# Rescheduling of the input projection, the state-table transposes and the first state products around the tile transposes

A Trainium2 kernel in raw Bass, reviewed for correctness before it was run.

## The reference

~~~python
import math
import jax, jax.numpy as jnp
from jax import lax
import numpy as np
D_MODEL = 1024
BATCH = 1
SEQ = 128
DEPTH = 1
DEC_BATCH = 1
DEC_SEQ = 1024
PAST_LEN = 128
GRID_W = 64
D_MIX = D_MODEL
D_POOL = D_MIX // 2
POOL_WINDOWS = (2, 4, 8, 16)
POOL_GROUP = D_POOL // len(POOL_WINDOWS)
D_SSM = D_MIX - D_POOL
SSM_P = 16
SSM_G = D_SSM // SSM_P
SSM_N = 64
D_FF = 4 * D_MODEL
EPS = 1e-6
kernel_name = "hybrid_pool_s5_dit_prefix_step"
F32 = jnp.float32
def _rmsnorm(x, g):
    xf = x.astype(F32)
    y = xf * lax.rsqrt(jnp.mean(xf * xf, axis=-1, keepdims=True) + EPS) * g.astype(F32)
    return y.astype(x.dtype)
def _adaln(cvec, w, b):
    m = jnp.dot(jax.nn.silu(cvec), w) + b
    return [t[:, None, :] for t in jnp.split(m, 6, axis=-1)]
def _bounds(n, w):
    t = jnp.arange(n)
    return jnp.clip(t - w // 2, 0, n), jnp.clip(t + w // 2, 0, n)
def _pool_mean_1d(u, w):
    n = u.shape[1]
    s = jnp.pad(jnp.cumsum(u, axis=1), ((0, 0), (1, 0), (0, 0)))
    lo, hi = _bounds(n, w)
    tot = jnp.take(s, hi, axis=1) - jnp.take(s, lo, axis=1)
    cnt = (hi - lo).astype(F32)[None, :, None]
    return tot / cnt
def _pool_mean_2d(u, w, rows):
    b, n, ch = u.shape
    g = u.reshape(b, rows, GRID_W, ch)
    s = jnp.cumsum(jnp.cumsum(g, axis=1), axis=2)
    s = jnp.pad(s, ((0, 0), (1, 0), (1, 0), (0, 0)))
    r0, r1 = _bounds(rows, w)
    c0, c1 = _bounds(GRID_W, w)
    def corner(r, c):
        return jnp.take(jnp.take(s, r, axis=1), c, axis=2)
    tot = corner(r1, c1) - corner(r0, c1) - corner(r1, c0) + corner(r0, c0)
    cnt = ((r1 - r0)[:, None] * (c1 - c0)[None, :]).astype(F32)[None, :, :, None]
    return (tot / cnt).reshape(b, n, ch)
def _pool_mixer(u, pool_w, pool_scale, rows):
    outs = []
    for gi, w in enumerate(POOL_WINDOWS):
        ug = u[..., gi * POOL_GROUP:(gi + 1) * POOL_GROUP].astype(F32)
        pm = _pool_mean_1d(ug, w) if rows is None else _pool_mean_2d(ug, w, rows)
        outs.append(jnp.einsum("blc,cd->bld", pm - ug, pool_w[gi].astype(F32)))
    out = jnp.concatenate(outs, axis=-1) * pool_scale.astype(F32)
    return out.astype(u.dtype)
def _discretize(a_re, a_im, log_dt, b_re, b_im):
    a = lax.complex(a_re.astype(F32), a_im.astype(F32))
    dt = jnp.exp(log_dt.astype(F32))[:, None]
    a_bar = jnp.exp(a * dt)
    bmat = lax.complex(b_re.astype(F32), b_im.astype(F32))
    b_bar = ((a_bar - 1.0) / a)[..., None] * bmat
    return a_bar, b_bar
def _combine(e1, e2):
    a1, b1 = e1
    a2, b2 = e2
    return a1 * a2, a2 * b1 + b2
def _ssm_mixer(u, p, h0):
    bsz, n, _ = u.shape
    ug = u.astype(F32).reshape(bsz, n, SSM_G, SSM_P)
    uc = ug.astype(jnp.complex64)
    y = p["ssm_d"].astype(F32) * ug
    finals = []
    for d in range(2):
        rev = d == 1
        a_bar, b_bar = _discretize(p["ssm_a_re"][d], p["ssm_a_im"][d], p["ssm_log_dt"][d],
                                   p["ssm_b_re"][d], p["ssm_b_im"][d])
        bu = jnp.einsum("gnp,blgp->blgn", b_bar, uc)
        if h0 is not None:
            bu = bu.at[:, -1 if rev else 0].add(a_bar * h0[d])
        _, h = lax.associative_scan(_combine, (jnp.broadcast_to(a_bar, bu.shape), bu),
                                    reverse=rev, axis=1)
        cmat = lax.complex(p["ssm_c_re"][d].astype(F32), p["ssm_c_im"][d].astype(F32))
        y = y + jnp.real(jnp.einsum("gpn,blgn->blgp", cmat, h))
        finals.append(h[:, 0] if rev else h[:, -1])
    y = jax.nn.gelu(y.reshape(bsz, n, D_SSM))
    out = y * jax.nn.sigmoid(jnp.dot(y, p["ssm_w_glu"].astype(F32)))
    return out.astype(u.dtype), finals
def _layer(x, cvec, p, rows, h0):
    sh1, sc1, g1, sh2, sc2, g2 = _adaln(cvec, p["w_ada"], p["b_ada"])
    h = _rmsnorm(x, p["norm_mix"]) * (1 + sc1) + sh1
    proj = jnp.dot(h, p["w_in"])
    pool_out = _pool_mixer(proj[..., :D_POOL], p["pool_w"], p["pool_scale"], rows)
    ssm_out, finals = _ssm_mixer(proj[..., D_POOL:], p, h0)
    mix = jnp.dot(jnp.concatenate([pool_out, ssm_out], axis=-1), p["w_out"])
    x = x + g1 * mix.astype(x.dtype)
    h = _rmsnorm(x, p["norm_mlp"]) * (1 + sc2) + sh2
    f = jnp.square(jax.nn.relu(jnp.dot(h, p["w_mlp1"])))
    x = x + g2 * jnp.dot(f, p["w_mlp2"]).astype(x.dtype)
    return x, finals
def setup_inputs(seed: int = 0) -> dict:
    key = jax.random.key(seed)
    ks = iter(jax.random.split(key, 40))
    def nrm(shape, scale):
        return jax.random.normal(next(ks), shape, F32) * scale
    n_idx = jnp.arange(SSM_N, dtype=F32)
    return {
        "x_prompt": nrm((BATCH, SEQ, D_MODEL), 1.0),
        "x_sample": nrm((DEC_BATCH, DEC_SEQ, D_MODEL), 1.0),
        "state_ssm": nrm((DEC_BATCH, DEPTH, 2, SSM_G, SSM_N, 2), 0.3),
        "c": nrm((DEC_BATCH, D_MODEL), 1.0),
        "c_ctx": nrm((D_MODEL,), 1.0),
        "norm_mix": 1.0 + nrm((DEPTH, D_MODEL), 0.02),
        "norm_mlp": 1.0 + nrm((DEPTH, D_MODEL), 0.02),
        "w_ada": nrm((DEPTH, D_MODEL, 6 * D_MODEL), 0.5 * D_MODEL ** -0.5),
        "b_ada": nrm((DEPTH, 6 * D_MODEL), 0.02),
        "w_in": nrm((DEPTH, D_MODEL, D_MIX), D_MODEL ** -0.5),
        "w_out": nrm((DEPTH, D_MIX, D_MODEL), D_MIX ** -0.5),
        "pool_w": nrm((DEPTH, len(POOL_WINDOWS), POOL_GROUP, POOL_GROUP), POOL_GROUP ** -0.5),
        "pool_scale": 1.0 + nrm((DEPTH, D_POOL), 0.1),
        "ssm_a_re": -0.5 + nrm((DEPTH, 2, SSM_G, SSM_N), 0.01),
        "ssm_a_im": math.pi * n_idx + nrm((DEPTH, 2, SSM_G, SSM_N), 0.01),
        "ssm_log_dt": jax.random.uniform(next(ks), (DEPTH, 2, SSM_G), F32,
                                         math.log(1e-3), math.log(1e-1)),
        "ssm_b_re": nrm((DEPTH, 2, SSM_G, SSM_N, SSM_P), (0.5 / SSM_P) ** 0.5),
        "ssm_b_im": nrm((DEPTH, 2, SSM_G, SSM_N, SSM_P), (0.5 / SSM_P) ** 0.5),
        "ssm_c_re": nrm((DEPTH, 2, SSM_G, SSM_P, SSM_N), (0.5 / SSM_N) ** 0.5),
        "ssm_c_im": nrm((DEPTH, 2, SSM_G, SSM_P, SSM_N), (0.5 / SSM_N) ** 0.5),
        "ssm_d": nrm((DEPTH, SSM_G, SSM_P), 1.0),
        "ssm_w_glu": nrm((DEPTH, D_SSM, D_SSM), D_SSM ** -0.5),
        "w_mlp1": nrm((DEPTH, D_MODEL, D_FF), D_MODEL ** -0.5),
        "w_mlp2": nrm((DEPTH, D_FF, D_MODEL), D_FF ** -0.5),
        "norm_out": 1.0 + nrm((D_MODEL,), 0.02),
    }
def reference(x_prompt, x_sample, state_ssm, c, c_ctx, norm_mix, norm_mlp, w_ada, b_ada,
              w_in, w_out, pool_w, pool_scale, ssm_a_re, ssm_a_im, ssm_log_dt, ssm_b_re,
              ssm_b_im, ssm_c_re, ssm_c_im, ssm_d, ssm_w_glu, w_mlp1, w_mlp2, norm_out):
    rows = x_sample.shape[1] // GRID_W
    def layer_params(l):
        return dict(norm_mix=norm_mix[l], norm_mlp=norm_mlp[l], w_ada=w_ada[l], b_ada=b_ada[l],
                    w_in=w_in[l], w_out=w_out[l], pool_w=pool_w[l], pool_scale=pool_scale[l],
                    ssm_a_re=ssm_a_re[l], ssm_a_im=ssm_a_im[l], ssm_log_dt=ssm_log_dt[l],
                    ssm_b_re=ssm_b_re[l], ssm_b_im=ssm_b_im[l], ssm_c_re=ssm_c_re[l],
                    ssm_c_im=ssm_c_im[l], ssm_d=ssm_d[l], ssm_w_glu=ssm_w_glu[l],
                    w_mlp1=w_mlp1[l], w_mlp2=w_mlp2[l])
    xp = x_prompt
    cctx = c_ctx[None, :]
    ctx_states = []
    for l in range(DEPTH):
        xp, finals = _layer(xp, cctx, layer_params(l), None, None)
        hs = jnp.stack(finals, axis=1)
        ctx_states.append(jnp.stack([jnp.real(hs), jnp.imag(hs)], axis=-1))
    new_state_ssm = jnp.stack(ctx_states, axis=1)
    y_prompt = _rmsnorm(xp, norm_out)
    xs = x_sample
    st = state_ssm.astype(F32)
    for l in range(DEPTH):
        h0 = lax.complex(st[:, l, ..., 0], st[:, l, ..., 1])
        xs, _ = _layer(xs, c, layer_params(l), rows, (h0[:, 0], h0[:, 1]))
    y_sample = _rmsnorm(xs, norm_out)
    return (y_prompt, y_sample, new_state_ssm)
_drawn_inputs = setup_inputs
def setup_inputs(seed=0):
    import zlib
    import numpy as np
    out = dict(_drawn_inputs(seed))
    spreads = {}
    factors = {'state_ssm': 4.738,
     'norm_mix': 3.119,
     'norm_mlp': 6.582,
     'pool_scale': 2.874,
     'ssm_a_re': 4.353,
     'ssm_c_re': 5.579,
     'ssm_c_im': 5.411,
     'norm_out': 2.856}
    for name, (base, spread) in spreads.items():
        noise = np.random.default_rng([zlib.crc32(name.encode()), seed]).standard_normal(out[name].shape)
        drawn = base * np.exp(spread * noise) if base else spread * noise
        out[name] = __import__('jax').numpy.asarray(drawn.astype(out[name].dtype))
    for name, factor in factors.items():
        out[name] = (out[name] * factor).astype(out[name].dtype)
    return out
~~~

## The kernel before

This version passed the check below.

Parts that the change does not touch are left out, as marked.

~~~python
import concourse.bass as bass
from concourse import mybir
F32 = mybir.dt.float32
F32R = mybir.dt.float32r
ALU = mybir.AluOpType
ACT = mybir.ActivationFunctionType
P = 128
D = 1024
KB = D // P
LAT, CTX = 1024, 128
T = LAT + CTX
TT = T // P
TG = 384
NG = T // TG
L = 8
CL, CC = LAT // L, CTX // L
CH = CL + CC
NR, NK = 16, CH // 16
KL = CL // 16
G, N, SP = 32, 64, 16
Q = 2 * G
DFF = 4 * D
FC = 256
NFC = DFF // FC
ROWS, GW = 16, 64
EPS = 1e-6
MAGIC = 1.5 * 2.0 ** 23
TWO_PI = (6.28125, 1.93500518798828125e-3, 3.0199159819e-7)
PITCH = GW + 8
PADDED = 31 * PITCH + 8
FLAT_CTX = ROWS * PITCH + 8
FLAT = FLAT_CTX + CTX + 8
GB = G // 2
MAP_AT = (6, 10)
C_AT = (13, 17)
STATES_AT = (5, 7)
ADA_AT = {14: 0, 16: 1, 18: 2, 21: 3, 22: 4, 23: 5}
SPLIT_AT = (2, 8, 14, 19)
FINAL_ORDER = (0, 1, 2, 3, 8, 4, 5, 6, 7)
WB_AT = {2: (0, 1), 3: (4, 5), 4: (2, 3), 5: (6, 7), 23: tuple(range(8, 16))}
WB_ORDER = [k for a in sorted(WB_AT) for k in WB_AT[a]]
TABLES = [(0, 0, 0), (0, 0, 1), (0, 1, 0), (0, 1, 1), (1, 1, 0), (1, 1, 1), (1, 0, 0), (1, 0, 1)]
IN_SEQ = [(0, 0), (1, 0), (0, 1), (0, 2), (1, 1), (1, 2)] + [(i, g) for i in range(2, 8) for g in range(NG)]
IN_END = {i: a for a, (i, g) in enumerate(IN_SEQ)}
BESIDE = {4: (0, 0, 3), 5: (0, 3, 6), 6: (0, 6, 8), 7: (1, 0, 3), 8: (1, 3, 8)}
KBYTE = 1024
RESERVED = 16 * KBYTE + 128
def build(nc, x_prompt, x_sample, state_ssm, vectors, w_ada, b_ada, w_in, w_out, pool_w, ssm_a_re, ssm_a_im, ssm_log_dt, ssm_b_re, ssm_b_im, ssm_c_re, ssm_c_im, ssm_d,
          ssm_w_glu, w_mlp1, w_mlp2, norm_out, inv_count, y_prompt, y_sample, new_state):
    V, S, PE, GP = nc.vector, nc.scalar, nc.tensor, nc.gpsimd
    def at(name, shape, offset, dt=F32):
        return nc.alloc_sbuf_tensor_at(name, list(shape), dt, offset=offset)
    R_X, R_W, R_RAW, R_A, R_U, R_P, R_S, R_C = (RESERVED + k * 512 for k in (0, 144, 208, 240, 304, 340, 376, 395))
    XH = at("x_hi", [P, KB, T], R_X, F32R)
    XL = at("x_lo", [P, KB, T], R_X + 36 * KBYTE, F32R)
    WH = [at(f"w_hi{i}", [P, 1024], R_W + i * 8 * KBYTE, F32R) for i in range(4)]
    WL = [at(f"w_lo{i}", [P, 1024], R_W + i * 8 * KBYTE + 4 * KBYTE, F32R) for i in range(4)]
    RAW = [at(f"raw{i}", [P, 1024], R_RAW + i * 4 * KBYTE) for i in range(4)]
    XS = [at(f"x_tile{i}", [P, D], R_W + 4 * i * KBYTE if i < 6 else R_A + 4 * (i - 1) * KBYTE) for i in range(TT)]
    SQ0 = at("square_dump0", [P, D], R_A + 16 * KBYTE)
    TPB = at("table_tmp", [P, D], R_A + 16 * KBYTE)
    HT0 = [at(f"h_tile{i}", [P, KB, P], o) for i, o in enumerate((R_S, R_P, R_P + 10 * KBYTE))]
    BIAS0 = at("ada_bias0", [1, 2048], R_P)
    ROW0 = at("ada_row0", [2, 512], R_P + 8 * KBYTE)
    BX = at("b_re_im", [P, Q, SP], R_P + 10 * KBYTE)
    BY = at("b_im_re", [P, Q, SP], R_P + 14 * KBYTE)
    small = [R_U]
    def tiny(name, shape):
        n = 4
        for x in shape[1:]:
            n *= x
        small[0] += (n + 31) // 32 * 32
        return at(name, shape, small[0] - (n + 31) // 32 * 32)
    LDT, DT = tiny("log_dt", [P, Q]), tiny("dt", [P, Q])
    AR, AI, EX, TH, KT, RT = (tiny(n, [P, Q]) for n in ("a_re", "a_im", "growth", "angle", "turns", "rest"))
    SR, SH, C0, NUM, DEN, RD = (tiny(n, [P, Q]) for n in ("sine", "half_sine", "cosine", "nom", "den", "rden"))
    M1, M2, M3, M4 = (tiny(f"m{i}", [P, Q]) for i in range(4))
    ZR, ZS, ZT, ZU = (tiny(n, [P, Q]) for n in ("z_re", "z_im_signed", "z_re_signed", "z_im_neg"))
    ZI = tiny("z_im", [P, Q])
    SGN = tiny("sign", [P, 1])
    TB = tiny("b_tmp", [P, Q, SP])
    PT = [tiny(f"pow_tmp{i}", [P, 4, Q]) for i in range(2)]
    assert small[0] <= R_P
    B1 = at("b_bar", [P, Q, SP], R_C)
    PR = at("pow_re", [P, L + 1, Q], R_C + 4096)
    PI = at("pow_im", [P, L + 1, Q], R_C + 6400)
    ID = at("identity", [P, P], R_C + 8704)
    AQ = at("a8_im_signed", [P, Q], R_C + 9216)
    ADA = [at(f"ada_cols{i}", [P, 2, KB], R_C + 9728 + 64 * i) for i in range(4)]
    COL = at("vector_cols", [P, 36], R_C + 9984)
    CONST = at("constants", [P, 4], R_C + 10144)
    EPSB, CSG, ONE = CONST[:, 0:1], CONST[:, 1:2], CONST[0:1, 2:4]
    STATS = at("stats", [P, 3, TT], R_C + 10176)
    STAT = [STATS[:, i, :] for i in range(3)]
    H0S = at("first_states", [P, Q], R_C + 10304)
    PROJ = [at(f"proj{i}", [P, L, CH], R_U + 9216 + i * 4608) for i in range(2)]
    WB = [at("to_state_a", [P, 2, GB, P], R_A), at("to_state_b", [P, 2, GB, P], R_W + 16 * KBYTE)]
    U = [at(f"u_chunks{i}", [P, GB, CH], R_U + i * 9216) for i in range(2)]
    H = [at("states_a", [P, G, NR, NK], R_P), at("states_b", [P, G, NR, NK], R_X + 18 * KBYTE)]
    E = [at("block_sums_a", [P, G, NK], R_S + 7680), at("block_sums_b", [P, G, NK], R_X + 72448)]
    FIN = at("ctx_final", [P, Q], R_C + 9472)
    CA = [at("from_state_a", [P, 2, GB, P], R_X), at("from_state_b", [P, 2, GB, P], R_W)]
    LOC = [at("local_a", [P, GB, P], R_X + 36 * KBYTE), at("local_b", [P, GB, P], R_X + 54 * KBYTE)]
    KKA = at("kernels_a", [SP, GB, 15, SP], R_W + 16 * KBYTE)
    KK = [[KKA[:, 0:8], KKA[:, 8:16]],
          [at(f"kernels_b{h}", [SP, 8, 15, SP], o)[:] for h, o in enumerate((R_X + 62 * KBYTE, R_X + 44 * KBYTE))]]
    Y = [at(f"y_chunks{i}", [P, GB, CH], R_U + i * 9216) for i in range(2)]
    C1 = at("c_signed", [P, Q, SP], R_A + 6 * KBYTE)
    C2 = at("c_turned", [P, Q, SP], R_A + 10 * KBYTE)
    TPQ = at("fold_pq", [P, 1152], R_S)
    TP, TQ = at("fold_p", [P, 576], R_S), at("fold_q", [P, 576], R_S + 2304)
    AR_, AI_ = ([at(f"a{8 << i}_{n}", [P, Q], R_S + 4608 + 512 * (i - 1) + 256 * k) for i in range(1, 7)]
                for k, n in enumerate(("re", "im_signed")))
    DD = at("d_diag", [SP, G, SP], R_S + 7680)
    ROW2 = [at("ada_row2_0", [2, 512], R_X + 16 * KBYTE)[0:2, :], at("ada_row2_1", [34, 512], R_S + 7680)[32:34, :]]
    POOL = at("pool_in", [P, 4, T], R_A + 14336)
    PB = [at(f"sums{i}", [P, PADDED], R_X + 8960 * i) for i in range(2)]
    RZ = at("column_sums", [P, PADDED], R_X + 36 * KBYTE)
    PAD0 = at("padded", [P, FLAT], R_X + 36 * KBYTE + 8960)
    CTXB = at("ctx_sums", [P, CTX], R_X + 36 * KBYTE + 14144)
    PWS = at("pool_w_sb", [P, 4, P], R_X + 36 * KBYTE + 15872)
    INV = at("inv_count_b", [P, T], R_S + 4608)
    ACC = at("acc", [P, TT, D], R_U)
    YR = at("y_rows", [P, 4, T], R_U)
    YH = at("y_hi", [P, 4, TG], R_A, F32R)
    YL = at("y_lo", [P, 4, TG], R_A + 6 * KBYTE, F32R)
    STO = at("state_out", [Q, N, 2], R_S + 9216)
    SZ = [at(f"sigmoid{i}", [P, TG], R_S + 1536 * i) for i in range(2)]
    SO = at("ssm_out", [P, TG], R_S + 3072)
    GBT = at("gate_b", [P, 2, D], R_C)
    GLUW = [(at(f"glu_w_hi{i}", [P, 1024], R_P + 8 * i * KBYTE, F32R), at(f"glu_w_lo{i}", [P, 1024], R_P + (8 * i + 4) * KBYTE, F32R))
            for i in range(2)]
    POOLW = [(at(f"pool_w_hi{i}", [P, 1024], R_A + 8 * i * KBYTE, F32R), at(f"pool_w_lo{i}", [P, 1024], R_A + (8 * i + 4) * KBYTE, F32R))
             for i in range(4)]
    FH = at("f_hi", [P, 2, T], R_A, F32R)
    FL = at("f_lo", [P, 2, T], R_A + 9 * KBYTE, F32R)
    RL = [at(f"relu{i}", [P, TG], R_A + 18 * KBYTE + 1536 * i) for i in range(2)]
    FT = [at(f"f_tmp{i}", [P, TG], R_A + 21 * KBYTE + 1536 * i) for i in range(2)]
    BT = [at(f"gated{i}", [P, 512], R_A + 24 * KBYTE + 2048 * i) for i in range(4)]
    W2G = [at(f"w2_gated{i}", [P, D], R_A + (24 + 4 * i) * KBYTE) for i in range(2)]
    XN = [at(f"xn_tile{i}", [P, D], R_W + (16 + 4 * i) * KBYTE) for i in range(2)]
    HT1 = [at(f"h1_tile{i}", [P, KB, P], R_W + (24 + 4 * i) * KBYTE) for i in range(2)]
    NO = at("norm_out_b", [P, D], R_S + 4608)
    SQ = at("square_dump", [P, D], R_S)
    XT = [at("x_again0", [P, D], R_S + 4608), at("x_again1", [P, D], R_S)]
    BANK = [nc.alloc_psum_tensor(f"bank{i}", [P, 512], F32) for i in range(8)]
    def scratch(name, shape):
        return nc.dram_tensor(name, shape, F32, kind="Internal").ap()
    UD, YD = scratch("u_rows", (512, T)), scratch("ssm_rows", (512, T))
    GD = scratch("gates", (2, 2, D))
    names = ["raw0", "raw1", "raw2", "raw3", "ada_used", "w_hi", "w_split", "mm_act", "mm_dve", "ev_act",
             "ev_dve", "vec_in", "dtab_in", "b_in", "bias0_in", "xt0", "xt1", "xt2", "xt3", "xt4", "xt5", "xt6", "xt7", "xt8", "id_ready", "id_zero", "sgn_ready",
             "dve", "powers", "chain", "silu_done", "ada_mm", "row_ready", "ada_cols",
             "tab_dt", "tab_e", "tab_th", "tab_sin", "sq", "root", "xn", "tr", "aff_d", "aff_a", "h_hi", "h_lo",
             "st_in", "in_mm", "in_ev", "in_part", "ud_w0", "ud_w1", "ud_w2", "ud_w3", "u_in0", "u_in1", "u_in2", "u_in3", "u_gp0", "u_gp1", "u_gp2", "u_gp3",
             "wbt", "wbt_mm", "wb_ready", "st_mm", "st_part", "st_act", "st_dve", "cs_in", "c_ready", "dd_in", "dd_ready",
             "pad_zero", "rz_zero", "pad_act", "pad_read", "inv_in", "inv_read", "pooled", "pw_in", "map_mm", "map_ev",
             "ca_ready", "kk_mm", "kk_ready", "loc_in0", "loc_in1", "filled", "cx_h", "y_mm", "y_ev", "yd_w0", "yd_w1", "yd_g", "yr0", "yr1", "yr2",
             "row2", "cols2", "gates_w", "acts", "part_ev", "gated", "xt_in0", "xt_in1", "xc_in", "root_inv", "gb_in", "y_split_hi", "y_split", "so", "so_hi",
             "mix_hi", "mix_pool", "mix_ready", "acc", "f_ready", "fin_mm", "fin_ready", "fin_out", "no_in",
             "w2_gated", "gated_ctx", "y_final", "out_w", "tabs", "ada0", "sqr"]
    sem = {n: nc.alloc_semaphore(n) for n in names}
    s = type("Sems", (), sem)
    x_in = [s.xt0, s.xt1, s.xt2, s.xt3, s.xt4, s.xt5, s.xt6, s.xt7, s.xt8]
    u_in = [[s.u_in0, s.u_in1], [s.u_in2, s.u_in3]]
    u_gp = [[s.u_gp0, s.u_gp1], [s.u_gp2, s.u_gp3]]
    loc_in = [s.loc_in0, s.loc_in1]
    yd_w = [s.yd_w0, s.yd_w1]
    uds = [s.ud_w0, s.ud_w1, s.ud_w2, s.ud_w3]
    N_ADA0, N_IN, N_ADA2, N_HALF, N_GLU = 16, 8, 2 * (KB + 1), 4, 2
    FIRST_IN = N_ADA0
    FIRST_ADA2 = FIRST_IN + N_IN
    FIRST_GLU = FIRST_ADA2 + 2 * N_ADA2
    FIRST_OUT2 = FIRST_GLU + N_GLU
    FIRST_OUT1 = FIRST_OUT2 + N_HALF
    FIRST_MLP = FIRST_OUT1 + N_HALF
    W_GLU, W_OUT2, W_OUT1, W1 = N_IN, N_IN + N_GLU, N_IN + N_GLU + N_HALF, N_IN + N_GLU + 2 * N_HALF
    raw_in = [s.raw0, s.raw1, s.raw2, s.raw3]
    PARTS = [1, 0, 2, 3, 4, 5]
    IN_MB = [4, 5, 6, 7, 0, 1, 2, 3]
    def raw_landed(eng, n):
        eng.wait_ge(raw_in[n % 4], 16 * (n // 4 + 1))
    def w_split_bufs(w):
        if w < N_IN:
            return WH[w % 2], WL[w % 2]
        if w < W_OUT2:
            return GLUW[w - W_GLU]
        if W_OUT1 <= w < W1:
            return POOLW[w - W_OUT1]
        i = (2, 3, 0, 1)[w - W_OUT2] if w < W_OUT1 else (w - W1) % 4
        return WH[i], WL[i]
    ada_v = w_ada[0].rearrange("(k p) n -> p k n", p=P)
    in_v = w_in[0].rearrange("(k p) n -> p k n", p=P)
    glu_v = ssm_w_glu[0].rearrange("(k p) n -> p k n", p=P)
    w1_v = w_mlp1[0].rearrange("(k p) n -> p k n", p=P)
    xs_v = x_sample.rearrange("(j c) d -> c j d", j=L)
    ys_v = y_sample.rearrange("(j c) d -> c j d", j=L)
    A_STRAIGHT = 12
    B_STRAIGHT, ADDED = 36, 18
    def y_split(g):
        if g == NG - 1:
            return YH[:], YL[:]
        cols = slice((g + 1) * TG, (g + 2) * TG)
        return XH[:, 4:KB, cols], XL[:, 4:KB, cols]
    def turn_banks(t):
        return (BANK[4], BANK[5]) if t % 2 == 0 else (BANK[6], BANK[7])
    LAG = 3
    def rows(buf, r0, r1, shift=0):
        o = (r0 + 8) * PITCH + 8
        return buf[:, o:o + (r1 - r0) * PITCH].rearrange("p (r c) -> p r c", c=PITCH)[:, :, 0:GW]
    pad_rows = PAD0[:, 8:8 + ROWS * PITCH].rearrange("p (r c) -> p r c", c=PITCH)[:, :, 0:GW]
    pad_ctx = PAD0[:, FLAT_CTX:FLAT_CTX + CTX]
    def halves(st):
        return (1, 0) if st == 0 else (1 << (st - 1), 1 << (st - 1))
    block = nc.Block()
    block.__enter__()
    def lat_j3(ap):
        return ap.rearrange("p (j c) -> p j c", c=CL)
    def lat_jrk(ap):
        return ap.rearrange("p (j r k) -> p j r k", r=NR, k=KL)
    def map_parts(i):
        g = i % NG
        lat = (slice(0, TG), slice(3 * g, 3 * g + 3)) if g < 2 else (slice(0, 256), slice(6, 8))
        return lat, g == NG - 1
    def map_evs(i):
        return 4 * (i // NG) + (1, 2, 4)[i % NG]
    def by_block(ap, ks):
        return ap[:, 0:LAT].rearrange("p (j r k) -> p k r j", j=L, k=KL)[:, ks]
    def ctx_by_chunk(ap):
        return ap[:, LAT:T].rearrange("p (j c) -> p c j", c=CC)
    def in_order(ap):
        return ap.rearrange("p (k r j) -> p k r j", r=NR, j=L)
    def u_dst(b, h, j):
        return U[b][j * SP:(j + 1) * SP, 8 * h:8 * h + 8, :]
    def u_src(b, h, j):
        i = 2 * b + h
        return UD[i * P:(i + 1) * P, j * CH:(j + 1) * CH].rearrange("(g p) t -> p g t", p=SP)
    def wb_bank(k):
        n = WB_ORDER.index(k)
        return BANK[4 + n % 4] if n < 8 else BANK[5 + (n - 8) % 3]
    @block.sync
    def _(sp):
        def free(n):
            m = n - 4
            if m < 0:
# ... lines 246 to 314 left out
        sp.wait_ge(s.y_mm, 8)
        for g in range(NG):
            load_y(0, g)
        store_y(1, 0)
# ... lines 319 to 321 left out
        sp.wait_ge(s.y_mm, 16)
        for g in range(NG):
            load_y(1, g)
        for i in range(2, N_HALF):
# ... lines 326 to 355 left out
    def _(gp):
# ... lines 357 to 446 left out
        gp.wait_ge(s.y_mm, 16)
        gp.wait_ge(s.y_split, 2 * NG)
        gp.dma_start(GBT[:].rearrange("p a d -> p (a d)"), GD[0].rearrange("a d -> (a d)").partition_broadcast(P)).then_inc(s.gb_in, 16)
        load_counts(2)
# ... lines 451 to 480 left out
    def _(act):
# ... lines 482 to 565 left out
        def project(a):
            i, g = IN_SEQ[a]
            act.wait_ge(s.in_mm, a + 1)
            src = BANK[a % 4][:, 0:TG]
# ... lines 570 to 601 left out
        def sign_c(t, by):
            act.wait_ge(s.cs_in, 64)
            S.activation(t[:], t[:], ACT.Copy, scale=by).then_inc(s.c_ready, 1)
        for a in range(NG * N_IN):
            i, g = IN_SEQ[a]
            project(a)
            for k in WB_AT.get(a, ()):
                turned_wb(k)
            if g == NG - 1 and i + 2 < N_IN:
                split_hi(i + 2, FIRST_IN + i + 2)
            if a in STATES_AT:
                for p_ in range(8 * STATES_AT.index(a), 8 * STATES_AT.index(a) + 8):
                    if p_ == 12:
                        act.wait_ge(s.wbt, 8)
# ... lines 616 to 666 left out
        def map_out(i):
            act.wait_ge(s.map_mm, NG * (i // NG + 1))
            gi, ((cols, ks), has_ctx) = i // NG, map_parts(i)
            by = COL[:, 32 + gi:33 + gi]
            S.activation(by_block(POOL[:, gi, :], ks), in_order(map_bank(i)[:, cols]), ACT.Copy, scale=by).then_inc(s.map_ev, 1)
# ... lines 672 to 733 left out
        a = 0
        for g in range(NG):
            for m in range(4):
                act.wait_ge(s.mm_act, a + 1)
# ... lines 738 to 742 left out
        for o_ in range(18):
# ... lines 744 to 755 left out
            if o_ == MAP_AT[1] + 1:
                for g in range(NG):
                    map_hi(g)
            if o_ in (13, 14, 15):
# ... lines 760 to 819 left out
    def _(dve):
# ... lines 821 to 1129 left out
        for b in range(2):
            for g in range(NG):
                dve.wait_ge(s.y_split_hi, NG * b + g + 1)
                hi, lo = (v[:, 2 * b:2 * b + 2] for v in y_split(g))
                tt(lo, YR[:, 2 * b:2 * b + 2, g * TG:(g + 1) * TG], hi.bitcast(F32), ALU.subtract).then_inc(s.y_split, 1)
        for w in range(2, N_HALF):
            split_lo(W_OUT2 + w, FIRST_OUT2 + w)
        a = 0
        for g in range(NG):
            cols = slice(g * TG, (g + 1) * TG)
            for m in range(4):
# ... lines 1141 to 1151 left out
        for gi in range(3):
            dve.wait_ge(s.mix_hi, gi + 1)
            tt(XL[:, gi, :], POOL[:, gi, :], XH[:, gi, :].bitcast(F32), ALU.subtract).then_inc(s.mix_pool, 1)
        for g in range(NG):
            (cols, ks), has_ctx = map_parts(g)
            bank = BANK[(4, 5, 7)[g]]
# ... lines 1158 to 1255 left out
    def _(pe):
# ... lines 1257 to 1292 left out
        def project(a, k0, k1):
            i, g = IN_SEQ[a]
            if k0 == 0:
                if g == 0:
# ... lines 1297 to 1310 left out
        for t in range(TT):
            if t == 1:
                pe.wait_ge(s.ada0, 2)
            turn_tile(t, XS[t], 0)
            if t in BESIDE:
                project(*BESIDE[t])
        def turn_wb(k):
            b, d, i = k // 8, k // 4 % 2, k % 4
# ... lines 1319 to 1347 left out
        def ada_unit2(u):
# ... lines 1349 to 1365 left out
            last.then_inc(s.ada_used, 1)
        for a in range(2, NG * N_IN):
            project(a, 0, KB)
            for k in WB_AT.get(a, ()):
                turn_wb(k)
            if a in STATES_AT:
                for p_ in range(8 * STATES_AT.index(a), 8 * STATES_AT.index(a) + 8):
                    states(p_)
            if a in ADA_AT:
# ... lines 1375 to 1427 left out
        def channel_map(i):
            gi, g = i // NG, i % NG
            if i < 4:
                pe.wait_ge(s.y_ev, 2 * (13 + i))
# ... lines 1432 to 1483 left out
        a = 0
        for g in range(NG):
            pe.wait_ge(s.y_split, NG + g + 1)
            yh, yl = y_split(g)
            for m in range(4):
# ... lines 1489 to 1542 left out
        for o_ in range(18):
            pe.wait_ge(s.mix_ready, 4 * (o_ // 6 + 1))
            out_block(o_, W_OUT2)
            if o_ in MAP_AT:
                for i in range(NG):
                    channel_map(6 + NG * MAP_AT.index(o_) + i)
        pe.wait_ge(s.w_split, W_OUT1 + N_HALF)
        pe.wait_ge(s.mix_pool, 3 + KL + 1)
# ... lines 1551 to 1570 left out
_INS = ["x_prompt", "x_sample", "state_ssm", "vectors", "w_ada", "b_ada", "w_in", "w_out",
        "pool_w", "ssm_a_re", "ssm_a_im", "ssm_log_dt", "ssm_b_re", "ssm_b_im", "ssm_c_re", "ssm_c_im",
        "ssm_d", "ssm_w_glu", "w_mlp1", "w_mlp2", "norm_out"]
_OUTS = [(CTX, D), (LAT, D), (1, 1, 2, G, N, 2)]
# ... lines 1575 to 1610 left out
def kernel(**inputs):
# ... lines 1612 to 1618 left out
    args = [nc.dram_tensor(n, a.shape, mybir.dt.from_np(a.dtype), kind="ExternalInput").ap() for n, a in arrays.items()]
    outs = [nc.dram_tensor(f"out_{i}", shape, F32, kind="ExternalOutput").ap() for i, shape in enumerate(_OUTS)]
# ... lines 1621 to 1625 left out
~~~

## The change

The change reorders the input projection so that weight block 0 runs over all three token groups before block 1 starts. The first 128 state-space rows are then complete one step earlier. The turning of the `WB` tables moves one step earlier to match, and the first eight state products move from step 5 to step 4. Beside the tile transposes, the tensor engine now runs `(0, 0)` in three pieces and then the whole of `(0, 1)` after tile 8, in place of a split `(1, 0)`.

~~~diff
--- before.py
+++ after.py
@@ -32,18 +32,18 @@
 FLAT = FLAT_CTX + CTX + 8
 GB = G // 2
 MAP_AT = (6, 10)
 C_AT = (13, 17)
-STATES_AT = (5, 7)
+STATES_AT = (4, 7)
 ADA_AT = {14: 0, 16: 1, 18: 2, 21: 3, 22: 4, 23: 5}
 SPLIT_AT = (2, 8, 14, 19)
 FINAL_ORDER = (0, 1, 2, 3, 8, 4, 5, 6, 7)
-WB_AT = {2: (0, 1), 3: (4, 5), 4: (2, 3), 5: (6, 7), 23: tuple(range(8, 16))}
+WB_AT = {1: (0, 1), 2: (4, 5), 3: (2, 3), 4: (6, 7), 23: tuple(range(8, 16))}
 WB_ORDER = [k for a in sorted(WB_AT) for k in WB_AT[a]]
 TABLES = [(0, 0, 0), (0, 0, 1), (0, 1, 0), (0, 1, 1), (1, 1, 0), (1, 1, 1), (1, 0, 0), (1, 0, 1)]
-IN_SEQ = [(0, 0), (1, 0), (0, 1), (0, 2), (1, 1), (1, 2)] + [(i, g) for i in range(2, 8) for g in range(NG)]
+IN_SEQ = [(i, g) for i in range(2) for g in range(NG)] + [(i, g) for i in range(2, 8) for g in range(NG)]
 IN_END = {i: a for a, (i, g) in enumerate(IN_SEQ)}
-BESIDE = {4: (0, 0, 3), 5: (0, 3, 6), 6: (0, 6, 8), 7: (1, 0, 3), 8: (1, 3, 8)}
+BESIDE = {4: (0, 0, 3), 5: (0, 3, 6), 6: (0, 6, 8), 8: (1, 0, 8)}
 KBYTE = 1024
 RESERVED = 16 * KBYTE + 128
 def build(nc, x_prompt, x_sample, state_ssm, vectors, w_ada, b_ada, w_in, w_out, pool_w, ssm_a_re, ssm_a_im, ssm_log_dt, ssm_b_re, ssm_b_im, ssm_c_re, ssm_c_im, ssm_d,
           ssm_w_glu, w_mlp1, w_mlp2, norm_out, inv_count, y_prompt, y_sample, new_state):
~~~

## The check

The check is the build for the chip, then a run in the instruction-level simulator with its race detector on. The run must end, and the outputs must be finite and agree with the reference within bounds. The ways it can end:

A. it passes
B. a data race: two accesses to the same memory (SBUF, PSUM or DRAM) that nothing orders, a PSUM bank conflict among them
C. a semaphore race: a wait that different increments can meet, or an increment or clear that is not ordered with a wait and can change what the wait sees
D. deadlock or hang: instructions wait on each other for ever, whether the build finds the cycle, the simulator stops, or the run times out
E. NaN or inf turns up in an output or on the way
F. wrong values: finite, but they differ from the reference by more than the check allows
G. a read of memory that was never written or still holds another tile's data, or an access out of bounds
H. the build refuses the kernel: no space, an operand or instruction that the hardware rules do not allow, or a check of the builder such as low-precision accumulation
I. the chip stops the program with an error

## The review, before the run

Only schedule constants change, so each one has to be followed into every engine that walks it. The hidden helper bodies are inferred from names and visible call sites.

**Projection order.** `IN_SEQ` becomes (0,0),(0,1),(0,2),(1,0),(1,1),(1,2). Both PE and ACT decode `i, g = IN_SEQ[a]` and use bank `a % 4`, so they agree. `IN_END` is derived from the list: block 0 now ends at a=2 and block 1 at a=5. ACT issues `split_hi(i + 2, ...)` at `g == NG - 1`, that is after a=2 and a=5. A reuse wait built on `IN_END` follows along.

**BESIDE.** Steps 0 and 1 are still covered exactly once: k 0–3, 3–6 and 6–8 for a=0, then 0–8 for a=1 at t=8. The tile transposes use banks 4–7 and these projections use banks 0 and 1, so no bank overlaps. Step a=1 now reads columns 384–767, which come from tiles 3–5. PE has already issued those transposes, so a wait for their affine results can be met. If that wait were tied to `a` rather than `i`, this would be a race; the code is hidden, so a small doubt remains.

**WB_ORDER and banks.** The sorted order is still 0,1,4,5,2,3,6,7,8…15, so `wb_bank` is unchanged.

**WB_AT, the place that deserves the least trust.** The keys were 2,3,4,5,23 and are now 1,2,3,4,23. Two loops consume them.

- ACT walks `for a in range(NG * N_IN)` and calls `turned_wb(k)` for `WB_AT.get(a, ())`. It visits a=1 and so handles k=0 and k=1.
- PE walks `for a in range(2, NG * N_IN)` and calls `turn_wb(k)`. It never visits a=1.

PE runs a=0 and a=1 in the tile loop through `project(*BESIDE[t])`, and that path has no `turn_wb`. The old smallest key, 2, matched PE's loop start. The new key 1 lies before it, so `turn_wb(0)` and `turn_wb(1)` are never issued. PE transposes 14 tables while ACT expects 16.

Assume one `wbt_mm` increment per table and an ACT wait of position + 1:

1. PE finishes project(2) and turns k=4 and k=5 into banks 6 and 7. `wbt_mm` is 2.
2. ACT at a=1 waits for 1 and then 2 on behalf of k=0 and k=1. The wrong transposes meet those waits. It evacuates banks 4 and 5, which still hold tile 8's transposed data.
3. PE at a=3 turns k=2 and k=3, making 4. ACT's k=4 and k=5 (waits 3 and 4) pass.
4. PE at a=4 turns k=6 and k=7, making 6. ACT's k=2 and k=3 (waits 5 and 6) pass.
5. ACT at a=4 reaches k=6 and waits for 7. PE's next table is k=8 at a=23.

PE cannot reach a=23. After a=4 it runs `states(0)` to `states(7)`, whose banks and results ACT helps to drain. At a=7 it needs the rest of the first half's tables. Even without the state products, project(9) reuses bank 1 and needs a=5 evacuated, while ACT stands at a=4. PE and ACT wait on each other. Even with no such block, the final count of 14 cannot meet a wait for 16.

**A race before the hang?** The stale reads of banks 4 and 5 look ordered. PE's project(2) needs tiles 6–8 already evacuated, `turn_wb(4)` follows it, and ACT's wait is on that increment. PE's later write to bank 4 should wait for `wb_ready`. Those banks were fully written by tile transposes, so there is no unwritten read. The data in tables 0 and 1 would be wrong, but no output is finished before the stop.

**STATES_AT.** PE and ACT both use (4, 7) with the same 8-product split, so their counts agree. With `IN_MB[0] = 4`, the first eight groups need only i=0, complete at a=2.

**Build.** No shape, address, dtype or operand changes. The loops still emit legal instructions.

Chances: A 3%, B 4%, C 1%, D 88%, E 1%, F 2%, G 1%, H 0%, I 0%.

Forecast: D

## The result

The version deadlocked.

~~~text
DeadlockException: Deadlock detected!
simulate(): machine quiescent with 22 timeline(s) still parked — deadlock:
  core 0 I-1039: parked on SemWait { wait: SyncWait { sync_type: semaphore, id: 163, ant_name: Some("wbt_mm"), wait_mode: sem_ge_imm, wait_value: Some(7), wait_reg: None }, receive_overhead_ns: 8 }
  core 0 I-1041: parked on DeviceAcquire { device: Engine { engine: Activation, component: WAIT_STAGE }, role: OTHER, parts: DeviceParts { mask: 65535, mode: 0 } }
  core 0 I-1043: parked on DeviceAcquire { device: Engine { engine: Activation, component: WAIT_STAGE }, role: OTHER, parts: DeviceParts { mask: 65535, mode: 0 } }
  core 0 I-1044: parked on DeviceAcquire { device: Engine { engine: Activation, component: WAIT_STAGE }, role: OTHER, parts: DeviceParts { mask: 65535, mode: 0 } }
  core 0 I-1046: parked on DeviceAcquire { device: Engine { engine: Activation, component: WAIT_STAGE }, role: OTHER, parts: DeviceParts { mask: 65535, mode: 0 } }
  core 0 I-1047: parked on DeviceAcquire { device: Engine { engine: Activation, component: WAIT_STAGE }, role: OTHER, parts: DeviceParts { mask: 65535, mode: 0 } }
  core 0 I-1049: parked on DeviceAcquire { device: Engine { engine: Activation, component: WAIT_STAGE }, role: OTHER, parts: DeviceParts { mask: 65535, mode: 0 } }
  core 0 I-1050: parked on DeviceAcquire { device: Engine { engine: Activation, component: WAIT_STAGE }, role: OTHER, parts: DeviceParts { mask: 65535, mode: 0 } }
  core 0 I-1052: parked on DeviceAcquire { device: Engine { engine: Activation, component: WAIT_STAGE }, role: OTHER, parts: DeviceParts { mask: 65535, mode: 0 } }
  core 0 I-1058: parked on DeviceAcquire { device: Engine { engine: Activation, component: ISSUE_QUEUE }, role: OTHER, parts: DeviceParts { mask: 65535, mode: 0 } }
  core 0 I-2106: parked on SemWait { wait: SyncWait { sync_type: semaphore, id: 167, ant_name: Some("st_act"), wait_mode: sem_ge_imm, wait_value: Some(4), wait_reg: None }, receive_overhead_ns: 7 }
  core 0 I-2107: parked on DeviceAcquire { device: Engine { engine: DVE, component: WAIT_STAGE }, role: OTHER, parts: DeviceParts { mask: 65535, mode: 0 } }
  core 0 I-2108: parked on DeviceAcquire { device: Engine { engine: DVE, component: WAIT_STAGE }, role: OTHER, parts: DeviceParts { mask: 65535, mode: 0 } }
  core 0 I-2110: parked on DeviceAcquire { device: Engine { engine: DVE, component: WAIT_STAGE }, role: OTHER, parts: DeviceParts { mask: 65535, mode: 0 } }
  core 0 I-2112: parked on DeviceAcquire { device: 
~~~

## The repair

A later version passed the same check. Against the failing version:

~~~diff
--- before.py
+++ after.py
@@ -31,19 +31,19 @@
 FLAT_CTX = ROWS * PITCH + 8
 FLAT = FLAT_CTX + CTX + 8
 GB = G // 2
 MAP_AT = (6, 10)
 C_AT = (13, 17)
 STATES_AT = (4, 7)
 ADA_AT = {14: 0, 16: 1, 18: 2, 21: 3, 22: 4, 23: 5}
 SPLIT_AT = (2, 8, 14, 19)
 FINAL_ORDER = (0, 1, 2, 3, 8, 4, 5, 6, 7)
-WB_AT = {1: (0, 1), 2: (4, 5), 3: (2, 3), 4: (6, 7), 23: tuple(range(8, 16))}
+WB_AT = {2: (0, 1, 4, 5), 3: (2, 3), 4: (6, 7), 23: tuple(range(8, 16))}
 WB_ORDER = [k for a in sorted(WB_AT) for k in WB_AT[a]]
 TABLES = [(0, 0, 0), (0, 0, 1), (0, 1, 0), (0, 1, 1), (1, 1, 0), (1, 1, 1), (1, 0, 0), (1, 0, 1)]
 IN_SEQ = [(i, g) for i in range(2) for g in range(NG)] + [(i, g) for i in range(2, 8) for g in range(NG)]
 IN_END = {i: a for a, (i, g) in enumerate(IN_SEQ)}
 BESIDE = {4: (0, 0, 3), 5: (0, 3, 6), 6: (0, 6, 8), 8: (1, 0, 8)}
 KBYTE = 1024
 RESERVED = 16 * KBYTE + 128
 def build(nc, x_prompt, x_sample, state_ssm, vectors, w_ada, b_ada, w_in, w_out, pool_w, ssm_a_re, ssm_a_im, ssm_log_dt, ssm_b_re, ssm_b_im, ssm_c_re, ssm_c_im, ssm_d,
           ssm_w_glu, w_mlp1, w_mlp2, norm_out, inv_count, y_prompt, y_sample, new_state):
~~~

## Why

**The fault.** The failing version has `WB_AT = {1: (0, 1), 2: (4, 5), 3: (2, 3), 4: (6, 7), 23: tuple(range(8, 16))}`. Two engines walk this table over different ranges.

- The scalar engine runs `for a in range(NG * N_IN)` and calls `turned_wb(k)` for every k in `WB_AT.get(a, ())`. With `NG` = 3 and `N_IN` = 8 it visits a = 0 to 23.
- The tensor engine runs `for a in range(2, NG * N_IN)` and calls `turn_wb(k)`. Steps 0 and 1 are done earlier, in the tile loop, through `project(*BESIDE[t])`, with no `turn_wb` call beside it.

Key 1 is therefore visited by the consumer only. `turn_wb(0)` and `turn_wb(1)` are never emitted: 14 transposes stand against 16 drains.

**The arithmetic.** `WB_ORDER` is 0, 1, 4, 5, 2, 3, 6, 7, 8 to 15. The helper bodies are left out above. Taking one `wbt_mm` increment per table and a wait of position plus one, the counts are:

| step | tables turned by PE | `wbt_mm` after | tables drained by ACT | waits |
|---|---|---|---|---|
| a=1 | none | 0 | 0, 1 | 1, 2 |
| a=2 | 4, 5 | 2 | 4, 5 | 3, 4 |
| a=3 | 2, 3 | 4 | 2, 3 | 5, 6 |
| a=4 | 6, 7 | 6 | 6, 7 | 7, 8 |

Each early wait is met by transposes of other tables, so nothing stops until a=4. There the drain of table 6 waits for 7 while the count is 6. The message shows this wait: I-1039 parked on `wbt_mm` with `wait_value: Some(7)`, and Activation instructions queued in `WAIT_STAGE`.

**Waiter and holder in code order.** On the scalar engine, the waiter stands at a=4, after `project(4)` and before that step's `if a in STATES_AT` block. On the tensor engine, the seventh increment is `turn_wb(8)` at a=23. It comes after `states(0)` to `states(7)` at a=4, the second group at a=7, and projections 5 to 23.

So the scalar engine waits for a tensor instruction far later in the program, and the tensor engine needs the scalar engine to get there. Projection a uses `BANK[a % 4]`, so a=9 needs bank 1 drained of a=5, which the scalar engine has not reached (the tensor engine's own wait for the bank is left out above).

The vector engine is caught as well: I-2106 waits for `st_act` to reach 4. By its name that semaphore is raised in the scalar engine's state block, behind the blocked wait; the lines that raise it are left out above.

**The repair.** One line changes: `WB_AT = {2: (0, 1, 4, 5), 3: (2, 3), 4: (6, 7), 23: tuple(range(8, 16))}`. The smallest key is again 2, where the tensor loop starts, so both engines visit every key and the eight first-half transposes are issued by a=4.

`WB_ORDER` is unchanged, so `wb_bank` still gives tables 0, 1, 4 and 5 the banks 4, 5, 6 and 7, all different. This is a cure: the missing transposes now exist, and no wait was lowered.

`STATES_AT = (4, 7)`, the new `IN_SEQ` and the new `BESIDE` stay in the version that passed, so none of them is the fault. Step 1 was already done beside the tiles before the change.

**Not settled.** The printed message breaks off before any entry that can be tied to the tensor engine. Its exact stopping place, at the state products or at a later projection, is not shown.

## On a chip

The hang would occur on the chip too: as the code stands, the scalar engine waits for a count that the tensor engine can raise only after work that itself needs the scalar engine. The Trainium skill page "Debugging Trainium Hangs" names an unsatisfiable set of semaphore waits as a usual cause of kernel hangs. No chip run is shown.

## The review in hindsight

The review found the fault and chose the right letter. The deciding step was to set the two loop headers side by side: ACT's `for a in range(NG * N_IN)` against PE's `for a in range(2, NG * N_IN)`, with the remark that PE's steps 0 and 1 run through `project(*BESIDE[t])`, "and that path has no `turn_wb`".

It then counted trip by trip and predicted the wait that the tool reports: "ACT at a=4 reaches k=6 and waits for 7." It also saw that the earlier waits would be met by the wrong transposes, which explains why the stop comes at a=4 and not at a=1.

Its account of why PE cannot go on ("At a=7 it needs the rest of the first half's tables") rests on helper bodies that are left out above, and the printed message does not show PE's position. The review did not depend on it: it added the bank 1 argument, which also rests on a wait left out above, and the total of 14 against 16, which with one increment per table is enough for a hang by itself.

## What to carry to other kernels

When a schedule table is indexed by step and read by several engines, compare the loop range of each reader with the smallest and largest key after every edit. A step peeled out of one engine's loop silently drops every table entry keyed to it, unless the peeled code issues those entries itself. With counting semaphores the shortfall can show up late, because later increments can meet the earlier waits, so count total increments against the last wait and find the first wait whose increment comes only after work that needs the waiter.
